# A change to a kernel

A Trainium2 kernel in raw Bass. Each change is traced through the code before it is run; then its result is given, and at the end why.

## The inputs

From the reference program:

~~~python
D_MODEL = 1024
BATCH = 1
SEQ = 512
DEPTH = 2
GRID_W = 64
Q_BLOCK = 128
ROPE_THETA = 10000.0
EPS = 1e-6
GQA_HEADS = 8
GQA_KV_HEADS = 2
GQA_GROUP = GQA_HEADS // GQA_KV_HEADS
GQA_HEAD_DIM = 64
GQA_WIDTH = GQA_HEADS * GQA_HEAD_DIM
GQA_KV_WIDTH = GQA_KV_HEADS * GQA_HEAD_DIM
MLA_HEADS = 8
MLA_Q_RANK = 256
MLA_KV_RANK = 128
MLA_NOPE_DIM = 64
MLA_ROPE_DIM = 32
MLA_V_DIM = 64
MLA_QK_DIM = MLA_NOPE_DIM + MLA_ROPE_DIM
MLA_WIDTH = MLA_HEADS * MLA_V_DIM
MIX_WIDTH = GQA_WIDTH + MLA_WIDTH
IN_SIZES = (GQA_WIDTH, GQA_KV_WIDTH, GQA_KV_WIDTH, MLA_Q_RANK, MLA_KV_RANK + MLA_ROPE_DIM)
IN_WIDTH = sum(IN_SIZES)
IN_OFFSETS = tuple(int(v) for v in np.cumsum(IN_SIZES)[:-1])
MEM_TOKENS = 256
MEM_HEADS = 4
MEM_HEAD_DIM = 128
MEM_WIDTH = MEM_HEADS * MEM_HEAD_DIM
N_EXPERTS = 16
EXPERT_FF = 512
EC_CAPACITY_FACTOR = 2
CHUNK = 64
D_MIX = D_MODEL
A_WIDTH = D_MIX // 4
A_HEADS = 4
A_HEAD_DIM = A_WIDTH // A_HEADS
A_BLOCK = 128
POOL_WINDOWS = (2, 4, 8, 16)
def setup_inputs(seed=0):
    out = dict(first_inputs(seed))
    for name, value in second_inputs(seed + 1).items():
        if name != "x":
            out[name + "_2"] = value
    return out
def setup_inputs(seed=0):
    import zlib
    import numpy as np
    out = dict(_drawn_inputs(seed))
    spreads = {}
    factors = {'ln_mem': 7.04, 'ln_mem_kv': 4.555, 'a_vnorm_g_2': 4.468, 'conv_b_2': 2.714}
    for name, (base, spread) in spreads.items():
        noise = np.random.default_rng([zlib.crc32(name.encode()), seed]).standard_normal(out[name].shape)
        drawn = base * np.exp(spread * noise) if base else spread * noise
        out[name] = __import__('jax').numpy.asarray(drawn.astype(out[name].dtype))
    for name, factor in factors.items():
        out[name] = (out[name] * factor).astype(out[name].dtype)
    return out
~~~

## The kernel

This version passes the check below. Parts that the changes do not touch are left out, as marked.

~~~python
from contextlib import ExitStack
import concourse.bass as bass
from concourse import mybir
F32 = mybir.dt.float32
F32R = mybir.dt.float32r
ALU = mybir.AluOpType
ACT = mybir.ActivationFunctionType
AX = mybir.AxisListType
EPS = 1e-6
KB = 1024
NT = 4
D = 1024
NSTAGE = 6
NW = 3
LAG = 5
NS = 39
N1 = 13
V1 = dict(ln_mix=(0, 8), ln_mem=(8, 8), ln_mem_kv=(16, 8), ln_ffn=(24, 8), qn=(32, 1), kn=(33, 1),
          mla_q=(34, 2), mla_kv=(36, 1), on=(37, 8))
NV1 = 45
V2 = dict(norm1=(0, 8), a_vnorm=(8, 2), b_scale=(10, 2), c_norm=(12, 4), norm2=(16, 8),
          conv_w=(24, 132), conv_b=(156, 44))
NV2 = 200
# ... lines 24 to 30 stand in the diff
    def __init__(self, sem, step=1):
        self.sem, self.step, self.n, self.val, self.strict = sem, step, 0, {}, False
    def mark(self, *keys):
        self.n += self.step
        for k in keys:
            self.val[k] = self.n
        return self.sem, self.step
    def point(self, *key):
        self.val[key] = self.n
    def at(self, *key):
        assert not self.strict or key in self.val, key
        return self.sem, self.val.get(key, 0)
    def free(self, b, n):
        return self.sem, self.val.get(("free", b, n), 0)
class Queue:
    def __init__(self, eng):
        self.eng, self.seen = eng, {}
    def wait_ge(self, sem, value):
        if self.seen.get(id(sem), 0) < value:
            self.eng.wait_ge(sem, value)
            self.seen[id(sem)] = value
class Dry:
    def same(self, *a, **k):
        return self
    matmul = transpose = activation = tensor_tensor = tensor_scalar = scalar_tensor_tensor = same
    tensor_copy = tensor_reduce = reciprocal = max = match_replace = tensor_tensor_scan = same
# ... lines 57 to 63 stand in the diff
OSQ = {4: 0, 0: 1, 1: 2, 2: 3, 3: 2, 5: 3, 6: 2, 7: 3}
OSQ_PAST = {3: 1, 5: 2, 6: 3, 7: 5}
OSQ_ADD = {1: 0, 2: 0, 3: 0, 5: 4, 6: 4}
OSQ_SUM = {3: (0, 3), 6: (4, 6), 7: (7, None)}
def place(i):
    if N1 <= i < N1 + 3:
        return NS + i - N1
    return i if i < N1 else (i - 3) % NS
class Order:
    def __init__(self):
# ... lines 74 to 76 left out
        self.cur = self.loaded = self.split = 0
        self.limit = NCH
# ... lines 79 to 82 left out
    def do(self, *step):
        self.steps.append(step)
    def take(self):
        b = min((b for b in self.banks if not b["held"]), key=lambda b: b["since"])
        b["held"] = True
        b["n"] += 1
        return b["i"], b["n"] - 1
    def drop(self, u):
        b = self.banks[u[0]]
        assert b["held"] and b["n"] - 1 == u[1]
        self.turn += 1
        b["held"], b["since"] = False, self.turn
# ... lines 95 to 104 left out
    def load(self, after=None):
        i = self.loaded
        if i >= min(NCH, self.limit):
            return
        self.loaded += 1
        self.do("load", i, after)
    def route_split(self, l):
        i = self.split
        assert i >= NW and i - NW in self.rel
        while self.loaded <= i:
            self.load()
        self.split += 1
        self.do("wroute", l, i)
        self.load()
    def do_split(self):
        i = self.split
        if i in ROUTE:
            return False
        if i >= min(NCH, self.limit) or (i >= NW and i - NW not in self.rel):
            return False
        while self.loaded <= i:
            self.load()
        self.split += 1
        if i in KROPE:
            self.do("wkrope", KROPE.index(i), i)
            self.load()
# ... lines 131 to 136 left out
        self.load()
        return True
    def half_split(self, l, h):
        i = self.split
        self.do("wlo_half", l, i, h)
        if h:
            self.split += 1
            self.load()
# ... lines 145 to 148 left out
    def chunk(self, ahead=2):
        i = self.cur
        self.cur += 1
# ... lines 152 to 156 left out
    def fm(self, src, ns, N=512):
        i = self.chunk()
        u = self.take()
        self.do("fm", i, u, src, N)
# ... lines 161 to 164 left out
    def tm(self, src, K, ntile, out, before={}):
        us = [self.take() for _ in range(ntile)]
        for c in range(K // 2):
            if c in before:
                before[c]()
            i = self.chunk()
            for m in range(ntile):
                if (c, m) in before:
                    before[c, m]()
                last = c == K // 2 - 1
                self.do("tm", i, us[m], src, c, m, last, m == ntile - 1)
                if last:
                    out(m, us[m], i)
            self.rel.add(i)
# ... lines 179 to 183 left out
    def om(self, src, K, h, out, before={}):
# ... lines 185 to 197 left out
    def residual(self, ns):
        def go(f, u, key):
            self.do("add", (ns,), f, u, key)
# ... lines 201 to 211 left out
    def scale(self, ns, between=lambda: None):
        if ns == 6:
            self.do("nstat6", self.u6)
            self.drop(self.u6)
        elif ns:
            u = self.take()
            self.do("nstat", ns, u)
            self.drop(u)
        between()
        for part in ((0, 1) if ns == 6 else (0,)):
            u = self.take()
            self.do("nturn", ns, u, part)
            self.drop(u)
    def head(self, ns, s, scaled=True):
# ... lines 226 to 238 left out
        self.scale(ns, third)
# ... lines 240 to 306 left out
    def att_sums(self, l, p):
# ... lines 308 to 312 left out
        def sums():
# ... lines 314 to 316 left out
            self.do("osum", l, p, u)
# ... lines 318 to 335 left out
    def mixer(self, l):
# ... lines 337 to 339 left out
        ns = 3 * l
# ... lines 341 to 440 left out
        self.attention("mix", l, 8, 2, 512, between)
        self.do("point", "attended", l)
        self.do("mem_load", l)
        def rows():
            self.tick()
            self.do("mem_rows", l)
        self.om(("y", l), 8, 0, self.residual(3 * l + 1), {(0, 1): self.tick, 1: self.tick, (1, 2): rows, 3: self.flush})
        self.om(("y", l), 8, 1, self.residual(3 * l + 1),
                {c: lambda c=c: self.feat(("memkv", l), 2, 4 * c - 4) for c in (1, 2)})
# ... lines 450 to 473 stand in the diff
            self.do("mem_q", l, j, u, i)
            self.drop(u)
        def scores(d):
            u = self.take()
            self.do("mscores", l, d, u)
            self.drop(u)
        def turn_p(d):
            u = self.take()
            self.do("mturn", l, d, u)
# ... lines 483 to 494 left out
        scores(1)
        share(0)
        share(1)
        query(2)
        turn_p(0)
        scores(2)
        turn_p(1)
        scores(3)
        share(2)
# ... lines 504 to 510 stand in the diff
        turn_p(3)
        scores(5)
        values(0)
        share(4)
        share(5)
        values(1)
        scores(6)
        turn_p(4)
        scores(7)
        self.do("point", "scored", l)
        for i in range(26, 29):
            self.do("eload", l, i, ("scored",))
# ... lines 523 to 528 left out
        def last():
            values(3)
            self.do("point", "mem_done", l)
            for i in range(29, 34):
                self.do("eload", l, i, ("mem_done",))
        self.om(("mo", l), 4, 0, self.residual(3 * l + 2), {(0, 1): lambda: turn_p(6), (0, 2): both, (0, 3): last})
        self.om(("mo", l), 4, 1, self.residual(3 * l + 2), {(1, 0): lambda: self.route_split(l)})
        assert self.split == self.limit
        for j in range(NSTAGE):
            self.do("eload", l, 3 + j, ("split", self.limit - NSTAGE + j))
        self.do("point", "mem_out", l)
        for j in range(34, 38):
            self.do("eload", l, j, ("mem_out",))
    def moe(self, l):
        self.do("point", "moe", l)
        n = 192
        self.eload, self.ecur = NS + 3, 0
        def used(i):
            if place(i) >= NS:
                return
            if self.eload < n:
                self.do("eload", l, self.eload, ("chunk", i))
                self.eload += 1
            elif 3 <= place(i) < 3 + NSTAGE:
                self.limit = NCH
                self.load(("echunk", l, i))
# ... lines 555 to 557 left out
        assert self.split == self.cur == self.limit
        self.do("point", "router", l)
        u2 = self.take()
        self.do("nstat", 3 * l + 2, u2)
        self.drop(u2)
        for j in range(16, 22):
            self.do("eload", l, j, ("router",))
# ... lines 565 to 575 left out
                self.drop(u)
                if half:
                    self.do("xstore", l, m)
            del parts[:k]
        xtok(1)
        self.do("exp", l)
        xtok(3)
        u = self.take()
        self.do("softmax1", l, u)
        xtok(len(parts))
# ... lines 586 to 591 stand in the diff
        self.drop(u2)
        u2 = self.take()
        self.do("count", l, u2)
        self.drop(u2)
        def choose(j):
            self.do("select", l, j)
            u = self.take()
            self.do("gate", l, j, u)
            self.drop(u)
            if j < 2:
# ... lines 602 to 663 left out
        self.do("eload", l, 41, ("fetched",))
# ... lines 665 to 691 left out
    def mixer2(self, l):
        s = ("mix2", l)
        self.do("point", "mixer2", l)
        ns = 6 + 2 * l
# ... lines 696 to 740 left out
        def intra(p, keys, then):
            for j in keys:
# ... lines 743 to 778 left out
        def vout(m, u, i):
# ... lines 780 to 786 left out
        self.tm(s, 8, NT, vout, {c: lambda c=c: between(c) for c in range(4)})
# ... lines 788 to 815 left out
    def ffn(self, l):
        s = ("ffn", l)
        ns = 7 + 2 * l
# ... lines 819 to 867 left out
        self.tm(("inner", l), 22, NT, close(0), {2 * m + 2: lambda m=m: turn(m) for m in range(NT)})
        self.tm(("inner", l), 22, NT, close(1))
        self.do("final", NT - 1)
    def whole(self):
        self.do("start")
        for _ in range(NSTAGE):
            self.load()
# ... lines 875 to 908 left out
        assert self.cur == NCH
# ... lines 910 to 914 left out
class Layout:
    def __init__(self, nc, ps, dram):
        self.ps, self.dram = ps, dram
        n = [0]
        def at(name, off, shape, dt=F32):
            n[0] += 1
            return nc.alloc_sbuf_tensor_at(f"{name}_{n[0]}", shape, dt, offset=B0 + off)
        def A(name, off, shape, dt=F32):
            return at(name, OA + off, shape, dt)
# ... lines 924 to 966 left out
        self.stage = [at(f"stage{i}", OST + 4 * KB * i, [128, 1024]) for i in range(NSTAGE)]
# ... lines 968 to 1001 left out
        self.kT = A("kT", 24 * KB, [128, 4, 256])
# ... lines 1003 to 1011 left out
        self.eT = [self.eT] * 6 + [at("hT6", OH + 8 * KB, [128, 4, 128]), self.eT]
        self.Yh = at("Yh", OH + 12 * KB, [128, 1024], F32R)
        self.row = at("row", OH + 28 * KB, [128, 8, 64])
        self.SelT = at("SelT", OH + 30 * KB, [128, 512], F32R)
        self.Sel = T("Sel", 4 * KB, [128, 4, 256], F32R)
        self.Yl = T("Yl", 4 * KB, [128, 1024], F32R)
        self.th = T("th", 8 * KB, [128, 512])
        early = [A(f"ws{i}", (64 + 4 * i) * KB, [128, 1024]) for i in range(6)]
        wa = [A(f"wa{i}", 4 * i * KB, [128, 1024]) for i in range(16)]
        wr = [at(f"wr{i}", OWH + 4 * KB * i, [128, 1024]) for i in range(6)]
# ... lines 1022 to 1029 stand in the diff
        self.upto = T("upto", 4 * KB, [128, 128])
        self.ones = T("ones", 4 * KB + 512, [128, 128])
        self.mask = T("mask", 5 * KB, [128, 4, 16])
        self.aff = T("aff", 10 * KB, [128, 4, 16])
        self.posT = T("posT", 10 * KB + 256, [128, 4, 16])
        self.lg = T("lg", 10 * KB + 512, [128, 4, 16])
        self.affr = T("affr", 10 * KB + 768, [128, 4, 8, 8], F32R)
        self.m8 = T("m8", 11 * KB + 768, [16, 8])
        self.lgT = T("lgT", 6 * KB, [128, 512])
        self.Ar = [[A(f"Ar{i}_{j}", 5 * KB * i + 2 * (0, 1024, 1792, 2304)[j], [128, 512 - 128 * j]) for j in range(4)]
# ... lines 1040 to 1064 left out
        for l in range(2):
# ... lines 1066 to 1069 left out
            self.acts["memkv", l] = acts_of(self.mTh, self.mTl, 8)
            self.acts["y", l] = acts_of(self.ygh, self.ygl, 4) + acts_of(self.y1h, self.y1l, 4)
            self.acts["inner", l] = acts_of(self.inh, self.inl, 22)
    def pair(self, kind, l, p, h):
        if kind == "mem":
            return [(self.qT[:, p, :], self.kT[:, p, :])], lambda kt: self.mV[:, kt, 128 * p:128 * p + 128]
# ... lines 1076 to 1080 left out
    def expert(self, l, i):
        wg, wu, wd = self.dram["wg"], self.dram["wu"], self.dram["wd"]
# ... lines 1083 to 1102 left out
VEC0 = {"mix": "ln_mix", "memkv": "ln_mem_kv", "mem": "ln_mem", "moe": "ln_ffn"}
# ... lines 1104 to 1106 left out
def gain(M, s, l, k):
    if (s, l) == ("mix2", 0):
        return M.lng1[:, k:k + 1]
    if s in VEC0:
        c = l * NV1 + V1[VEC0[s]][0] + k
    else:
        c = 2 * NV1 + l * NV2 + V2[{"mix2": "norm1", "ffn": "norm2"}[s]][0] + k
    return M.vecs[:, c:c + 1]
def vec1(M, l, n, k=0):
    c = l * NV1 + V1[n][0] + k
    return M.vecs[:, c:c + 1]
def vec2(M, l, n, k=0):
# ... lines 1119 to 1125 left out
def pe_program(eng, S, M, steps):
    q, pe = Queue(eng), eng
    def claim(u):
        b, n = u
        if n:
            q.wait_ge(*S.act.free(b, n - 1))
            q.wait_ge(*S.dve.free(b, n - 1))
        return M.ps[b]
# ... lines 1134 to 1145 left out
    for name, *a in steps:
# ... lines 1147 to 1193 left out
        elif name == "nstat":
# ... lines 1195 to 1204 left out
            t.then_inc(*S.pe.mark(("nstat", ns)))
        elif name == "nturn":
# ... lines 1207 to 1216 left out
            t.then_inc(*S.pe.mark(("nturn", ns, part)))
        elif name == "fm":
            i, u, src, N = a
            q.wait_ge(*S.whi.at("w", i))
            q.wait_ge(*S.wlo.at("w", i))
            o = claim(u)[:, 0:N]
# ... lines 1223 to 1275 left out
        elif name == "tm":
# ... lines 1277 to 1288 left out
            if last and lastm:
                t.then_inc(*S.pe.mark(("tm", i, m), ("w", i)))
            elif last:
                t.then_inc(*S.pe.mark(("tm", i, m)))
# ... lines 1293 to 1381 left out
            kind, l, n, u = a
            o = claim(u)
            Pr = M.Pr[kind][n % 4]
            q.wait_ge(*S.act.at("exp", kind, l, n))
            for kt in range(NKEY[kind] // 128):
                t = pe.transpose(o[:, kt * 128:(kt + 1) * 128], Pr[:, kt * 128:(kt + 1) * 128], M.ident)
            t.then_inc(*S.pe.mark(("turn_p", kind, l, n)))
        elif name == "mscores":
            l, d, u = a
# ... lines 1391 to 1397 stand in the diff
            t.then_inc(*S.pe.mark(("mscores", l, d)))
        elif name == "mturn":
            l, d, u = a
            o = claim(u)
            q.wait_ge(*S.dve.at("mshare", l, d))
            for kt in range(2):
                for i in range(2):
                    c = kt * 256 + i * 128
                    t = pe.transpose(o[:, c:c + 128], M.Pr["mem"][d % 2][:, i, kt * 128:(kt + 1) * 128], M.ident)
# ... lines 1407 to 1439 left out
        elif name == "osum":
# ... lines 1441 to 1452 left out
            t.then_inc(*S.pe.mark(("osum", l, p)))
# ... lines 1454 to 1456 left out
            q.wait_ge(*S.act.at("lgT", l))
            q.wait_ge(*S.dve.at("gsum"))
            for m in range(NT):
                t = pe.matmul(o[:, m * 16:(m + 1) * 16], M.lgT[:, m * 128:(m + 1) * 128], M.gsum[:, :], start=True, stop=True)
            t.then_inc(*S.pe.mark(("lg_turn", l)))
        elif name == "softmax1":
            l, u = a
            o = claim(u)
            q.wait_ge(*S.dve.at("aff", l))
# ... lines 1466 to 1475 stand in the diff
            for m in range(NT):
                t = pe.transpose(o[:, m * 16:(m + 1) * 16], M.work[:, m * 128:(m + 1) * 128], M.ident[0:16, 0:16])
            t.then_inc(*S.pe.mark(("work_turn", l)))
        elif name == "count":
            l, u = a
            o = claim(u)
            mask = M.mask[:, :, :].rearrange("p m e -> p (m e)")
            q.wait_ge(*S.dve.at("upto", l))
            q.wait_ge(*S.pool.at("ones", l))
# ... lines 1485 to 1531 left out
        elif name == "expert1":
# ... lines 1533 to 1536 left out
            for e in range(2):
                q.wait_ge(*S.slot[place(c + e)].at("e", l, c + e))
                w.append(M.slots[l][place(c + e)])
# ... lines 1540 to 1557 left out
        elif name == "expert2":
            l, j, k, hs, Y, c = a
            w = []
            for e in range(2):
                q.wait_ge(*S.slot[place(c + e)].at("e", l, c + e))
                w.append(M.slots[l][place(c + e)])
# ... lines 1564 to 1642 left out
def act_program(eng, S, M, steps):
    q, ac = Queue(eng), eng
    def copy(o, i, *keys, f=ACT.Copy, **kw):
        return ac.activation(o, i, f, **kw).then_inc(*S.act.mark(*keys))
    for name, *a in steps:
        if name == "point":
            S.act.point("point", *a)
        elif name == "start":
            ac.dma_start(M.c0[:, :], M.dram["c0"]).then_inc(*S.c0.mark(("c0",)))
# ... lines 1652 to 1654 left out
        elif name == "x_sq":
            m, = a
            q.wait_ge(*S.x_in[m].at("x_in"))
            ac.activation(M.xsq[:, m, :], M.xn[:, m, :], ACT.Square, scale=1.0 / 32.0,
# ... lines 1659 to 1664 left out
        elif name == "prep":
# ... lines 1666 to 1668 left out
            if src[0] != "moe":
                q.wait_ge(*S.vec.at("vec"))
                copy(M.acts[src][k][0], M.x[:, k, :], ("hi", src, k), scale=gain(M, *src, k))
            if ns == 0:
                continue
            if k > 1:
                q.wait_ge(*(S.pe if ns == 6 else S.pool).at("nacc", ns, k - 2 if ns == 6 else max(k - 2, 1)))
            copy(M.nsq[k % 2][:, :], M.x[:, k, :], ("nsq", ns, k), f=ACT.Square)
        elif name == "nturn":
            ns, u, part = a
            q.wait_ge(*S.pe.at("nturn", ns, part))
            copy((M.R0 if part else M.R[ns])[:, :], M.ps[u[0]][:, :], ("R", ns, part), ("free",) + u)
        elif name == "whi":
            i, = a
# ... lines 1683 to 1690 stand in the diff
        elif name == "whi_half":
            l, i, h = a
            c = slice(512 * h, 512 * h + 512)
            q.wait_ge(*S.stage[i % NSTAGE].at("load", i))
            q.wait_ge(*S.pe.at("w", i - NW))
            ac.activation(M.whi[i % NW][:, c], M.stage[i % NSTAGE][:, c], ACT.Copy).then_inc(*S.whi.mark(("w", i, h), ("w", i)))
        elif name == "feat":
            (s, l), us, ntile, k0 = a
            N = ntile * 128
            q.wait_ge(*S.pe.at("point", "attended", l))
            q.wait_ge(*S.dve.at("point", "attended", l))
            q.wait_ge(*S.pool.at("point", "attended", l))
# ... lines 1703 to 1708 stand in the diff
            b = M.ps[u[0]]
            ac.activation(b[:, :], M.xt[:, m, h * 512:(h + 1) * 512], ACT.Square, scale=1.0 / 32.0,
                          accum_out=M.st[:, 4 * h + m:4 * h + m + 1]).then_inc(
                *S.act.mark(("ss", 10, m, h), ("free",) + u))
        elif name == "final":
            m, = a
            q.wait_ge(*S.pool.at("scale", 10, m))
            q.wait_ge(*S.dve.at("closed", m))
            q.wait_ge(*S.pe.at("point", "closing", m))
            copy(M.xn[:, m, 0:512], M.xt[:, m, 0:512], ("final", m), scale=M.st[:, 8 + m:9 + m])
# ... lines 1719 to 1742 left out
        elif name == "head_hi":
# ... lines 1744 to 1748 left out
            else:
                copy(M.qs[2 * int(tile[1]) + g][r, :], M.raw[SLOT[tile]][r, :], ("qh", l, tile, g), ("heads", l, tile, g),
                     scale=64 ** -0.5)
# ... lines 1752 to 1759 left out
        elif name == "mq":
            l, h, u, i0, i1 = a
            q.wait_ge(*S.pe.at("mq", l, h))
            copy(M.mq[0:64, h, :], M.ps[u[0]][0:64, :], ("mq", l, h), ("free",) + u, scale=96 ** -0.5)
# ... lines 1764 to 1851 left out
        elif name == "mem_rows":
            l, = a
            for m in range(2):
                q.wait_ge(*S.mem_in[m].at("mem", l))
                ac.activation(M.mj[:, m, :], M.mx[:, m, :], ACT.Square, scale=1.0 / 32.0,
                              accum_out=M.st[:, 12 + m:13 + m]).then_inc(*S.act.mark(("mj", l, m)))
        elif name == "mem_k":
# ... lines 1859 to 1861 left out
            copy(M.kT[:, j, :], M.ps[u[0]][:, 0:256], ("mem_k", l, j), ("free",) + u)
        elif name == "mem_v":
            l, m, u, i = a
            q.wait_ge(*S.pe.at("tm", i, m))
            copy(M.mV[:, m, :], M.ps[u[0]][:, :], ("mem_v", l, m), ("free",) + u)
        elif name == "mem_q":
            l, j, u, i = a
            q.wait_ge(*S.dve.at("rs", i))
            copy(M.qT[:, j, :], M.ps[u[0]][:, :], ("mem_q", l, j), ("free",) + u, scale=128 ** -0.5)
        elif name == "logits":
# ... lines 1872 to 1877 stand in the diff
            copy(M.lg[:, :, :], M.lg[:, :, :], ("exp", l), f=ACT.Exp)
        elif name == "xtok":
            l, m, half, u = a
            q.wait_ge(*S.pe.at("xtok", l, m, half))
            q.wait_ge(*S.pe.at("point", "router", l))
            all_before(q, S, "moe", l)
            o = M.xtk[:, m, half * 512:half * 512 + 512].rearrange("p (c k r) -> p c k r", c=2, k=2)
            x = M.ps[u[0]][:, :].rearrange("p (c r k) -> p c k r", c=2, k=2)
            copy(o, x, ("xtok", l, m, half), ("free",) + u)
        elif name == "xstore":
# ... lines 1888 to 1890 left out
            ac.dma_start(M.dram["xrow"][l][m * 128:(m + 1) * 128, :], M.xtk[:, m, :]).then_inc(*S.xrow[m].mark(("xrow", l)))
        elif name == "xg":
            l, = a
            q.wait_ge(*S.pe.at("nstat", 3 * l + 2))
# ... lines 1895 to 1897 left out
        elif name == "gx":
# ... lines 1899 to 1901 left out
            for k, u in enumerate(us):
                q.wait_ge(*S.pe.at("gx", l, k))
                copy(M.xin[:, k, :], M.ps[u[0]][:, 0:128], ("gx", l, k), ("free",) + u,
                     scale=M.gperm[:, 8 * l + k:8 * l + k + 1])
        elif name == "xT":
# ... lines 1907 to 1911 left out
            for i in range(2 if j == 0 and h == 0 else 0, 4):
                k = 4 * h + i
                copy(M.xin[:, k, :], M.ps[u[0]][:, i * 128:(i + 1) * 128],
                     *((("xin", l, j, h), ("free",) + u) if i == 3 else ()), scale=M.gperm[:, 8 * l + k:8 * l + k + 1])
        elif name == "act":
# ... lines 1917 to 1921 left out
            copy(M.th[:, :], M.ps[G[0]][:, :], ("th", l, j), f=ACT.Tanh, scale=M.st[:, 168 + j:169 + j])
# ... lines 1923 to 1930 left out
        elif name == "yout":
# ... lines 1932 to 1936 left out
            copy(M.Yh[:, h * 512:(h + 1) * 512], M.ps[u[0]][:, :], ("Yh", l, j, h),
                 scale=M.st[:, 160 + j:161 + j])
# ... lines 1939 to 1952 left out
        elif name == "blend":
            l, j, u = a
            q.wait_ge(*S.pe.at("blend", l, j))
            copy(M.xb[j][:, 16:528], M.ps[u[0]][:, :], ("blend", l, j), ("free",) + u, scale=vec2(M, l, "b_scale", j))
        elif name == "V2":
            l, m, u, i = a
            q.wait_ge(*S.pe.at("tm", i, m))
            c = ROWS[6 + 2 * l] + m
            copy(M.V[:, m, :], M.ps[u[0]][:, :], ("V2", l, m), ("free",) + u, scale=M.st[:, c:c + 1])
# ... lines 1962 to 1993 left out
        elif name == "silu_g":
            l, j, u, i = a
            q.wait_ge(*S.dve.at("rs", i))
            copy(M.g[:, j, :], M.ps[u[0]][:, :], ("tanh_g", l, j), f=ACT.Tanh, scale=0.5)
# ... lines 1998 to 2003 left out
        elif name == "conv":
# ... lines 2005 to 2012 left out
            copy(M.t3[s + c][:, :], M.ps[u[0]][:, :], ("conv", l, j, c), f=ACT.Identity, bias=vec2(M, l, "conv_b", t),
                 scale=vec2(M, l, "conv_w", 88 + t))
        elif name == "taps":
            l, j, c, u = a
            if c == 0:
                s = 3 * (j % 2)
                q.wait_ge(*S.dve.at("conv", l, j, 0))
                copy(M.t3[s + 2][:, :], M.t3[s][:, :], ("tanh_f", l, j), f=ACT.Tanh, scale=0.5)
# ... lines 2021 to 2024 left out
def pool_program(eng, S, M, steps):
# ... lines 2026 to 2029 left out
    def power(o, n, *keys):
        after_own()
        gp.tensor_tensor(o, o, M.mhalf[:, 0:n], ALU.pow).then_inc(*S.pool.mark(*keys))
    q.wait_ge(*S.c0.at("c0"))
    q.wait_ge(*S.vec.at("vec"))
    for name, *a in steps:
# ... lines 2036 to 2043 left out
        elif name == "final":
            m, = a
            q.wait_ge(*S.dve.at("ss", 10, m))
            power(M.st[:, 8 + m:9 + m], 1, ("scale", 10, m))
# ... lines 2048 to 2057 left out
        elif name == "nstat0":
            q.wait_ge(*S.dve.at("nstat", 0))
            power(M.st[:, 0:4], 4, ("npow", 0))
        elif name == "nstat":
            ns, u = a
            q.wait_ge(*S.dve.at("nstat", ns))
# ... lines 2064 to 2120 left out
        elif name == "fetch":
# ... lines 2122 to 2128 left out
            gp.indirect_dma_start(M.xr[:, :], None, M.dram["xrow"][l][:, :],
                                  bass.IndirectOffsetOnAxis(M.idx[:, j:j + 1], 0)).then_inc(
                *S.xr.mark(("xr", l, j)))
        elif name == "m2_zero":
            l, = a
            q.wait_ge(*S.pe.at("nturn", 6 + 2 * l, int(l == 0)))
# ... lines 2135 to 2149 left out
def sp_program(eng, S, M, steps):
    q, sp = Queue(eng), eng
    for name, *a in steps:
        if name == "start":
            for m in range(NT):
                sp.dma_start(M.xn[:, m, :], M.dram["x"][m * 128:(m + 1) * 128, :]).then_inc(*S.x_in[m].mark(("x_in",)))
            sp.dma_start(M.vecs[:, :], M.dram["vecs"]).then_inc(*S.vec.mark(("vec",)))
        elif name == "load":
            i, after = a
            if i >= NSTAGE:
                q.wait_ge(*S.whi.at("w", i - NSTAGE))
# ... lines 2161 to 2167 stand in the diff
            sp.dma_start(M.lng[:, :], M.dram["fing"][0, 0:1, :].rearrange("a (k p) -> p (a k)", p=128),
                         allow_slow_non_contiguous=True).then_inc(
                *S.fing.mark(("fing", 0)))
        elif name == "mem_load":
            l, = a
            all_before(q, S, "attended", l)
            for m in range(2):
                sp.dma_start(M.mx[:, m, :], M.dram["mem"][m * 128:(m + 1) * 128, :]).then_inc(
                    *S.mem_in[m].mark(("mem", l)))
            if l == 0:
                for i in range(2):
                    c = i * NV1 + V1["ln_ffn"][0]
                    for half in range(2):
                        for k in range(2):
                            r, col = slice(64 * half, 64 * half + 64), 8 * i + k
                            sp.dma_start(M.gperm[r, col:col + 7:2], M.dram["vecs"][k::2, c + half:c + half + 7:2],
                                         allow_slow_non_contiguous=True).then_inc(*S.gperm.mark(("gperm",)))
        elif name == "mk_rope":
# ... lines 2186 to 2189 left out
            sp.dma_start(M.mk[64:128, 2 * p:2 * p + 2, :],
                         M.krope[64:128, :].unsqueeze(1).to_broadcast([64, 2, 512])).then_inc(*S.mk[p].mark(("mk", l)))
        elif name == "head_swap":
# ... lines 2193 to 2197 left out
            for r, o in QUARTERS:
                sp.dma_start(M.sq[s][r, :], M.raw[s][o, :]).then_inc(*S.swap[i % 2].mark(("head", l, tile)))
        elif name == "key_dup":
# ... lines 2201 to 2204 left out
            for t in (M.kh, M.kl):
                sp.dma_start(f(t[g][o, :]), f(t[g][r, :])).then_inc(*S.dup[g].mark(("dup", l)))
        elif name == "swap2":
            l, n = a
            x = (M.k if n % 2 else M.q)[:, n // 2, :]
            q.wait_ge(*S.act.at("qk", l, n))
            if n > 1:
                q.wait_ge(*S.dve.at("rot2", l, n - 2))
            for r, o in QUARTERS:
                sp.dma_start(M.rt[n % 2][r, :], x[o, :]).then_inc(*S.swap[n % 2].mark(("qk", l, n)))
# ... lines 2215 to 2224 stand in the diff
                q.wait_ge(*S.pe.at("gx", l, 1))
                q.wait_ge(*S.xr.at("xr", l, 0))
            elif after[0] == "stored":
                q.wait_ge(*S.act.at("xg", l, NT - 1))
                for m in range(NT):
                    q.wait_ge(*S.xrow[m].at("xrow", l))
            elif after[0] == "split":
                q.wait_ge(*S.whi.at("w", after[1]))
                q.wait_ge(*S.wlo.at("w", after[1]))
            elif after[0] == "chunk":
                q.wait_ge(*S.pe.at("e", l, after[1]))
            elif after[0] == "router":
                q.wait_ge(*S.pe.at("point", "router", l))
            s = place(i)
            sp.dma_start(M.slots[l][s][:, :], M.expert(l, i)).then_inc(*S.slot[s].mark(("e", l, i)))
        elif name == "rope_load":
            l, = a
            q.wait_ge(*S.pe.at("e", l, 171))
            for i, t in enumerate((M.cosg, M.sing)):
                sp.dma_start(t[:, :], M.dram[("rope1", "rope2")[l]][i]).then_inc(*S.rope.mark(("rope", l + 1)))
        elif name == "m2_load":
            l, = a
            all_before(q, S, "mixer2", l)
            s = M.dram["sgu"]
            sp.dma_start(M.sg[:, :, :], s[l, :, 0:512].rearrange("p (h t) -> p h t", h=4)).then_inc(
                *S.sgu[0].mark(("sgu", l)))
            sp.dma_start(M.bias[:, :, :], s[l, :, 512:768].rearrange("p (h t) -> p h t", h=2)).then_inc(
                *S.sgu[1].mark(("sgu", l)))
            sp.dma_start(M.bw[:, :, :], s[l, :, 768:1024].rearrange("p (h t) -> p h t", h=2)).then_inc(
                *S.sgu[2].mark(("sgu", l)))
            sp.dma_start(M.icnt[:, :, :], M.dram["pool"][:, 0:1024].rearrange("p (h t) -> p h t", h=2)).then_inc(
                *S.pool_in.mark(("pool", l)))
            sp.dma_start(M.dt[:, :, :], M.dram["dtab"]).then_inc(*S.dtab.mark(("dtab", l)))
        elif name == "fg_load":
            q.wait_ge(*S.act.at("hi", ("inner", 1), 21))
            q.wait_ge(*S.dve.at("lo", ("inner", 1), 21))
            sp.dma_start(M.fg[:, :], M.dram["fing"][1]).then_inc(*S.fing.mark(("fing", 1)))
        elif name == "final":
            m, = a
            for h, done in enumerate((S.act, S.dve)):
                c = slice(512 * h, 512 * h + 512)
                q.wait_ge(*done.at("final", m))
                sp.dma_start(M.dram["out"][m * 128:(m + 1) * 128, c], M.xn[:, m, c]).then_inc(*S.out[m].mark(("out",)))
# ... lines 2268 to 2270 left out
def dve_program(eng, S, M, steps):
    q, ve = Queue(eng), eng
    def tt(o, a, b, op, *keys):
        ve.tensor_tensor(o, a, b, op).then_inc(*S.dve.mark(*keys))
    def stt(o, a, s, b, op0, op1, *keys):
        ve.scalar_tensor_tensor(out=o, in0=a, scalar=s, in1=b, op0=op0, op1=op1).then_inc(*S.dve.mark(*keys))
    def ts(o, a, s1, op0, *keys, s2=None, op1=None):
        if op1 is None:
            ve.tensor_scalar(o, a, s1, None, op0).then_inc(*S.dve.mark(*keys))
        else:
            ve.tensor_scalar(o, a, s1, s2, op0, op1).then_inc(*S.dve.mark(*keys))
# ... lines 2282 to 2296 left out
    for name, *a in steps:
        if name == "point":
            S.dve.point("point", *a)
        elif name == "nstat0":
            q.wait_ge(*S.act.at("x_sq", NT - 1))
            ts(M.st[:, 0:4], M.st[:, 0:4], EPS, ALU.add, ("nstat", 0))
# ... lines 2303 to 2307 left out
        elif name == "low":
# ... lines 2309 to 2314 left out
            stt(lo, M.x[:, k, :], gain(M, *src, k), f(hi), ALU.mult, ALU.subtract, ("lo", src, k))
# ... lines 2316 to 2321 left out
        elif name == "nstat":
            ns, u = a
            q.wait_ge(*S.pe.at("nstat", ns))
            ts(M.st[:, 0:4], M.ps[u[0]][:, 0:4], 1.0 / 1024, ALU.mult, ("nstat", ns), ("free",) + u, s2=EPS, op1=ALU.add)
# ... lines 2326 to 2344 left out
            ve.tensor_reduce(M.ksel[:, 0:32], M.ident.rearrange("p (g e) -> p e g", g=4), AX.X, ALU.add).then_inc(*S.dve.mark())
            after_own()
            ve.tensor_copy(M.ksel[:, 32:48], M.ksel[:, 16:32]).then_inc(*S.dve.mark())
            ve.tensor_copy(M.ksel[:, 48:64], M.ksel[:, 0:16]).then_inc(*S.dve.mark(("ksel",)))
            tt(M.lng2[:, :, 1], M.lng[:, :], M.lng[:, :], ALU.mult)
            ve.memset(M.lng2[:, :, 0], 1.0).then_inc(*S.dve.mark(("lng",)))
        elif name == "wlo":
            i, = a
            q.wait_ge(*S.whi.at("w", i))
# ... lines 2354 to 2361 stand in the diff
            l, i = a
            q.wait_ge(*S.stage[i % NSTAGE].at("load", i))
            q.wait_ge(*S.pe.at("w", i - NW))
            c = l * NV1 + V1["ln_ffn" if name == "wroute" else "ln_mix"][0]
            ve.tensor_tensor(M.wrt[i % NW][:, :].rearrange("p (k e) -> p k e", k=8),
                             M.stage[i % NSTAGE][:, :].rearrange("p (k e) -> p k e", k=8)[:, :, 0:32],
                             M.vecs[:, c:c + 8].unsqueeze(2).to_broadcast([128, 8, 32]),
                             ALU.mult).then_inc(*S.wlo.mark(("w", i)))
        elif name == "wlo_half":
            l, i, h = a
            c = slice(512 * h, 512 * h + 512)
            q.wait_ge(*S.whi.at("w", i, h))
            ve.tensor_tensor(M.wlo[i % NW][:, c], M.stage[i % NSTAGE][:, c], f(M.whi[i % NW][:, c]),
                             ALU.subtract).then_inc(*S.wlo.mark(("w", i, h), ("w", i)))
        elif name == "feat":
            (s, l), us, ntile, k0 = a
            N = ntile * 128
# ... lines 2379 to 2384 stand in the diff
            ns, k, u, key = a
            q.wait_ge(*S.pe.at(*key))
            o = M.x[:, k, :]
            if ns == (7,):
                q.wait_ge(*S.dve.at("lnf", k))
            if ns[0] == "e" and ns[2] == 7:
                keys = [("x", 3 * ns[1] + 3, k)]
            else:
                keys = [("x",) + ns + (k,)]
            tt(o, o, M.ps[u[0]][:, :], ALU.add, ("free",) + u, *keys)
        elif name == "close":
            m, h, u, i = a
            q.wait_ge(*S.pe.at("tm", i, m))
# ... lines 2398 to 2413 left out
        elif name == "oscale":
            l, g, u = a
            q.wait_ge(*S.pe.at("osum", l, 4 * g + 3))
# ... lines 2417 to 2429 left out
        elif name == "lat":
# ... lines 2431 to 2433 left out
            for i, tile in enumerate(tiles):
# ... lines 2435 to 2438 left out
                keys = [("lat", l, t, i)]
                if i == len(tiles) - 1:
                    keys += [("lat", l, t), ("free",) + u]
                stt(M.tmp[i][:, :], M.raw[SLOT[tile]][:, :], vec1(M, l, "mla_q" if t == "cq" else "mla_kv", i),
                    M.ps[u[0]][:, :], ALU.mult, ALU.mult, *keys)
# ... lines 2444 to 2554 left out
        elif name == "y":
# ... lines 2556 to 2574 left out
            keys = [("y", l, g, j)]
            if g == 1 and j == 3:
                keys.append(("free",) + u)
            stt(M.tmp[j % 2][:, :], M.oT[:, POS["mix"][i], :], vec1(M, l, "on", i), rs, ALU.mult, ALU.mult, *keys)
# ... lines 2579 to 2614 left out
        elif name == "topk":
            l, u, u2 = a
            q.wait_ge(*S.pe.at("aff_turn", l))
            q.wait_ge(*S.pe.at("nstat", 3 * l + 2))
# ... lines 2619 to 2632 left out
            ts(M.mask[:, :, :], M.ps[u2[0]][:, 0:64].rearrange("p (m e) -> p m e", m=4), 0.0, ALU.is_lt, ("mask", l),
               ("free",) + u2)
# ... lines 2635 to 2664 left out
            ve.tensor_reduce(h, o[:, 4:6], AX.X, ALU.add).then_inc(*S.dve.mark(("free",) + u))
# ... lines 2666 to 2839 left out
        elif name == "final":
            m, = a
            q.wait_ge(*S.pool.at("scale", 10, m))
# ... lines 2843 to 2845 left out
def build(nc, x_in, mem_in, wpk, wg, wu, wd, vecs_in, c0_in, rope1_in, rope2_in, dtab_in, pool_in, sgu_in,
          fing_in, out):
    with ExitStack() as ctx:
        sems = []
        def signal(name, step=1):
            s = Signal(ctx.enter_context(nc.semaphore(name)), step)
            sems.append(s)
            return s
        S = Semaphores(signal)
# ... lines 2855 to 2860 stand in the diff
        for program in programs:
            program(Dry(), S, M, steps)
        for s in sems:
            s.n, s.strict = 0, True
        block = ctx.enter_context(nc.Block())
        @block.tensor
        def _(e):
            pe_program(e, S, M, steps)
        @block.scalar
# ... lines 2870 to 2880 left out
class Semaphores:
    def __init__(self, signal):
        self.pe, self.act, self.dve, self.pool = (signal(f"{e}_done") for e in ("pe", "act", "dve", "pool"))
        self.whi, self.wlo = signal("w_high"), signal("w_low")
        self.c0, self.vec = signal("const_in", 16), signal("vecs_in", 16)
        self.x_in = [signal(f"x_in{m}", 16) for m in range(NT)]
        self.out = [signal(f"out{m}", 16) for m in range(NT)]
        self.stage = [signal(f"stage_in{i}", 16) for i in range(NSTAGE)]
        self.slot = [signal(f"expert_in{i}", 16) for i in range(NS + 3)]
# ... lines 2890 to 2895 stand in the diff
        self.swap = [signal(f"swap_in{m}", 16) for m in range(2)]
        self.mem_in = [signal(f"mem_in{m}", 16) for m in range(2)]
        self.sgu = [signal(f"sgu_in{m}", 16) for m in range(3)]
        self.pool_in = signal("pool_in", 16)
def _consts(np):
    c0 = np.zeros((128, NC0), np.float32)
    c0[:, C_ID:C_ID + 128] = np.eye(128)
    R = np.zeros((128, 128), np.float32)
    for b in (0, 64):
# ... lines 2905 to 2943 left out
def kernel(**inputs):
# ... lines 2945 to 2948 left out
    I = {k: np.asarray(v) for k, v in inputs.items()}
# ... lines 2950 to 2984 left out
    wpk = np.stack(ch)
# ... lines 2986 to 3013 left out
    order = dict(x=I["x"][0], mem=I["mem"][0], wpk=wpk, wg=I["w_gate"], wu=I["w_up"], wd=I["w_down"],
# ... lines 3015 to 3017 left out
    for name, a in order.items():
        a = np.ascontiguousarray(a)
        arrays[f"in_{name}"] = a
        args.append(nc.dram_tensor(f"in_{name}", a.shape, _mybir.dt.from_np(a.dtype), kind="ExternalInput").ap())
    args.append(nc.dram_tensor("out_0", (512, 1024), F32, kind="ExternalOutput").ap())
# ... lines 3023 to 3025 left out
~~~

## The check

Each version is built for the chip and then run in the instruction-level simulator with its race detector on. The run must end, and the outputs must be finite and agree with the reference within bounds. A version can fail by a data race, a semaphore race, a deadlock, NaN or inf, wrong values, a read of memory that it has not written, or a refusal by the build. The simulator fills memory that was never written with NaN and refuses most reads of bytes that still belong to an earlier tile.

## Change 1, to the kernel above

~~~diff
--- before.py
+++ after.py
@@ -24,7 +24,11 @@
 NV = 2 * (NV1 + NV2)
 C_ID, C_RT, C_B64, C_ONE, C_IOTA, C_MH = 0, 128, 256, 258, 259, 323
 NC0 = 339
-NCH = 268
+NK1 = 3
+AHEAD = tuple(range(59, 59 + NK1))
+NCH = 268 - NK1
+ROWS_OF = [i for i in range(268) if i not in AHEAD]
+FIRST2 = 76 - NK1
 B0 = 16512
 OX, OH, OA, OST, OWH, OWL, OT, OC = (k * KB for k in (0, 16, 48, 136, 160, 172, 184, 196))
 class Signal:
@@ -57,7 +61,7 @@
     memset = dma_start = indirect_dma_start = wait_ge = then_inc = same
 SEQ = dict(mix=(4, 0, 1, 2, 3, 5, 6, 7), mem=(0, 1, 2, 3))
 POS = {kind: {p: i for i, p in enumerate(seq)} for kind, seq in SEQ.items()}
-ROUTE = (37, 75)
+ROUTE = (37, FIRST2 - 1)
 KROPE = (3, 41)
 DVE_TURN = (1, 3)
 EARLY = {0: ("k", 0), 1: ("k", 0), 2: ("q0", 0), 3: ("q0", 0), 4: ("q0", 1), 5: ("q0", 1), 6: ("k", 1), 7: ("k", 1)}
@@ -450,24 +454,35 @@
     def memory(self, l):
         self.do("point", "memory", l)
         self.do("early", l)
-        self.limit = self.cur + 17
+        self.limit = self.cur + (17 - NK1 if l else 17)
         ns = 3 * l + 1
         def key(j):
             i, u = self.fm(("memkv", l), None, 256)
             self.do("mem_k", l, j, u, i)
             self.drop(u)
-        key(0)
-        key(1)
+        def nstat():
+            u = self.take()
+            self.do("nstat", ns, u)
+            self.drop(u)
+        def nturn():
+            u = self.take()
+            self.do("nturn", ns, u, 0)
+            self.drop(u)
         def keys():
             key(2)
             key(3)
-        self.scale(ns, keys)
+        if l:
+            key(3)
+        else:
+            key(0)
+            key(1)
+            self.scale(ns, keys)
         def vout(m, u, i):
             self.do("mem_v", l, m, u, i)
             self.drop(u)
-        self.tm(("memkv", l), 8, 2, vout)
+        self.tm(("memkv", l), 8, 2, vout, {1: nstat, 3: nturn} if l else {})
         self.do("point", "mem_kv", l)
-        for i in range(22, 26):
+        for i in range(22, 26) if l else (22, 23, 10, 11):
             self.do("eload", l, i, ("mem_kv",))
         def query(j):
             i, u = self.fm(("mem", l), ns)
@@ -504,7 +519,7 @@
         share(3)
         query(3)
         self.do("point", "queried", l)
-        for i in (13, 38, 39, 40):
+        for i in (13, 38, 39, 40) if l else (13, 1, 2, 9):
             self.do("eload", l, i, ("queried",))
         turn_p(2)
         scores(4)
@@ -586,6 +601,13 @@
         self.do("xg", l)
         for j in range(14, 16):
             self.do("eload", l, j, ("stored",))
+        if l == 0:
+            for j in range(NK1):
+                u2 = self.take()
+                self.do("key_ahead", j, u2)
+                self.drop(u2)
+            for i in (24, 25, 38, 39, 40):
+                self.do("eload", l, i, ("key_ahead",))
         u2 = self.take()
         self.do("topk", l, u, u2)
         self.drop(u)
@@ -1022,8 +1044,13 @@
         wt = [at(f"wt{i}", OH + (16 + 4 * i) * KB, [128, 1024]) for i in range(3)] + [T("wt3", 0, [128, 1024])]
         wh = [at(f"wh{i}", OH + o * KB, [128, 1024]) for i, o in enumerate((28, 12, 4))]
         ws = at("ws6", OC + 1408, [128, 1024])
-        self.slots = [early[0:3] + [self.stage[(38 * (l + 1) + i) % NSTAGE] for i in range(NSTAGE)] + early[3:] + [ws] +
+        self.slots = [early[0:3] + [self.stage[((38, FIRST2)[l] + i) % NSTAGE] for i in range(NSTAGE)] + early[3:] + [ws] +
                       wr + wa[12:] + wa[4:12] + wa[0:4] + wt + wh for l in range(2)]
+        s = self.slots[0]
+        for i, j in ((1, 35), (2, 36), (9, 37), (10, 21), (11, 22)):
+            s[i], s[j] = s[j], s[i]
+        self.kw = [s[i] for i in (35, 36, 37)]
+        self.mT1 = A("mT1", 80 * KB, [128, 8, 256])
         xg = [T("xg0", 0, [128, 2, 256]), T("xg1", 8 * KB, [128, 2, 256])]
         self.xg = [xg[m // 2][:, m % 2, :] for m in range(NT)]
         self.work = T("work", 2 * KB, [16, 512])
@@ -1391,7 +1418,10 @@
             p, qd = divmod(d, 2)
             o = claim(u)
             q.wait_ge(*S.act.at("mem_q", l, p))
-            q.wait_ge(*S.act.at("mem_k", l, p))
+            if l and p < NK1:
+                q.wait_ge(*S.key_in.at("keys"))
+            else:
+                q.wait_ge(*S.act.at("mem_k", l, p))
             for i in range(2):
                 c = qd * 256 + i * 128
                 t = pe.matmul(o[:, i * 256:(i + 1) * 256], M.qT[:, p, c:c + 128], M.kT[:, p, :], start=True, stop=True)
@@ -1466,10 +1496,18 @@
             for m in range(NT):
                 t = pe.transpose(o[0:16, m * 128:(m + 1) * 128], M.aff[:, m, :], M.ident)
             t.then_inc(*S.pe.mark(("aff_turn", l)))
+        elif name == "key_ahead":
+            j, u = a
+            o = claim(u)[:, 0:256]
+            q.wait_ge(*S.key_w[j].at("key_w"))
+            for k in range(8):
+                q.wait_ge(*S.act.at("feat_ahead", k))
+                t = pe.matmul(o, M.kw[j][:, k * 128:(k + 1) * 128], M.mT1[:, k, :], start=k == 0, stop=k == 7)
+            t.then_inc(*S.pe.mark(("key_ahead", j)))
         elif name == "topk":
             l, u, u2 = a
             o = claim(u2)
-            for r in range(7):
+            for r in range(7 if l else 0):
                 q.wait_ge(*S.dve.at("round", l, r))
                 warm(o, 5)
             q.wait_ge(*S.dve.at("topk", l))
@@ -1683,8 +1721,8 @@
             q.wait_ge(*S.stage[i % NSTAGE].at("load", i))
             if i >= NW:
                 q.wait_ge(*S.pe.at("w", i - NW))
-            if i in (38, 76):
-                q.wait_ge(*S.pe.at("e", i // 38 - 1, 177))
+            if i in (38, FIRST2):
+                q.wait_ge(*S.pe.at("e", int(i > 38), 177))
             ac.activation(M.whi[i % NW][:, :], M.stage[i % NSTAGE][:, :], ACT.Copy).then_inc(*S.whi.mark(("w", i)))
         elif name in ("wroute", "wkrope"):
             S.whi.point("w", a[1])
@@ -1703,6 +1741,10 @@
             for k, u in enumerate(us, k0):
                 q.wait_ge(*S.pe.at("feat", s, l, k))
                 copy(M.acts[s, l][k][0][:, 0:N], M.ps[u[0]][:, 0:N], ("hi", (s, l), k), scale=gain(M, s, l, k))
+                if l == 0:
+                    q.wait_ge(*S.pe.at("osum", l, 7))
+                    q.wait_ge(*S.dve.at("y", l, 0, 3))
+                    copy(M.mT1[:, k, :], M.ps[u[0]][:, 0:N], ("feat_ahead", k), scale=gain(M, s, 1, k))
         elif name == "close":
             m, h, u, i = a
             q.wait_ge(*S.dve.at("close", m, h))
@@ -1872,6 +1914,10 @@
             l, u, i = a
             q.wait_ge(*S.pe.at("fm", i))
             copy(M.lgT[:, :], M.ps[u[0]][:, :], ("lgT", l), ("free",) + u)
+        elif name == "key_ahead":
+            j, u = a
+            q.wait_ge(*S.pe.at("key_ahead", j))
+            copy(M.kw[j][:, 0:256], M.ps[u[0]][:, 0:256], ("key_ahead", j), ("free",) + u)
         elif name == "exp":
             l, = a
             q.wait_ge(*S.dve.at("lg", l))
@@ -2161,7 +2207,7 @@
                 q.wait_ge(*S.wlo.at("w", i - NSTAGE))
             if after:
                 q.wait_ge(*S.pe.at("e", *after[1:]))
-            sp.dma_start(M.stage[i % NSTAGE][:, :], M.dram["wpk"][i]).then_inc(*S.stage[i % NSTAGE].mark(("load", i)))
+            sp.dma_start(M.stage[i % NSTAGE][:, :], M.dram["wpk"][ROWS_OF[i]]).then_inc(*S.stage[i % NSTAGE].mark(("load", i)))
         elif name == "start2":
             for i, t in enumerate((M.cosg, M.sing, M.mcs)):
                 sp.dma_start(t[:, :], M.dram["rope1"][i]).then_inc(*S.rope.mark(("rope", 0)))
@@ -2215,10 +2261,24 @@
         elif name == "early":
             l, = a
             all_before(q, S, "memory", l)
-            for i in (0, 1, 2, 9, 10, 11, 12):
+            for j in range(NK1):
+                if l:
+                    sp.dma_start(M.kT[:, j, :], M.dram["kmem"][:, 256 * j:256 * j + 256]).then_inc(
+                        *S.key_in.mark(("keys",)))
+                else:
+                    sp.dma_start(M.kw[j][:, :], M.dram["wpk"][AHEAD[j]]).then_inc(*S.key_w[j].mark(("key_w",)))
+            for i in (0, 1, 2, 9, 10, 11, 12) if l else (0, 12):
                 sp.dma_start(M.slots[l][i][:, :], M.expert(l, i)).then_inc(*S.slot[i].mark(("e", l, i)))
+        elif name == "key_ahead":
+            j, u = a
+            q.wait_ge(*S.act.at("key_ahead", j))
+            sp.dma_start(M.dram["kmem"][:, 256 * j:256 * j + 256], M.kw[j][:, 0:256]).then_inc(*S.key_out.mark(("key_out",)))
         elif name == "eload":
             l, i, after = a
+            if after[0] == "key_ahead":
+                q.wait_ge(*S.pe.at("key_ahead", NK1 - 1))
+                if i > 37:
+                    q.wait_ge(*S.key_out.at("key_out"))
             if after[0] in ("mem_kv", "queried", "scored", "mem_done", "mem_out"):
                 q.wait_ge(*S.pe.at("point", after[0], l))
             elif after[0] == "fetched":
@@ -2354,8 +2414,8 @@
             q.wait_ge(*S.stage[i % NSTAGE].at("load", i))
             if i >= NW:
                 q.wait_ge(*S.pe.at("w", i - NW))
-            if i in (38, 76):
-                q.wait_ge(*S.pe.at("e", i // 38 - 1, 177))
+            if i in (38, FIRST2):
+                q.wait_ge(*S.pe.at("e", int(i > 38), 177))
             ve.tensor_tensor(M.wlo[i % NW][:, :], M.stage[i % NSTAGE][:, :], f(M.whi[i % NW][:, :]),
                              ALU.subtract).then_inc(*S.wlo.mark(("w", i)))
         elif name in ("wroute", "wkrope"):
@@ -2379,6 +2439,8 @@
             for k, u in enumerate(us, k0):
                 hi, lo = M.acts[s, l][k]
                 q.wait_ge(*S.act.at("hi", (s, l), k))
+                if l == 0:
+                    q.wait_ge(*S.act.at("feat_ahead", k))
                 stt(lo[:, 0:N], M.ps[u[0]][:, 0:N], gain(M, s, l, k), f(hi[:, 0:N]), ALU.mult, ALU.subtract,
                     ("lo", (s, l), k), ("free",) + u)
         elif name == "add":
@@ -2855,6 +2917,7 @@
         ps = [ctx.enter_context(nc.psum_tensor(f"ps{i}", [128, 512], F32)) for i in range(8)]
         M = Layout(nc, ps, dict(x=x_in, mem=mem_in, wpk=wpk, wg=wg, wu=wu, wd=wd, vecs=vecs_in, c0=c0_in, rope1=rope1_in,
                                 rope2=rope2_in, dtab=dtab_in, pool=pool_in, sgu=sgu_in, fing=fing_in, out=out,
+                                kmem=nc.dram_tensor("kmem", (128, 256 * NK1), F32, kind="Internal").ap(),
                                 xrow=[nc.dram_tensor(f"xrow{l}", (512, D), F32, kind="Internal").ap() for l in range(2)]))
         steps = Order().whole()
         programs = (pe_program, act_program, dve_program, pool_program, sp_program)
@@ -2890,6 +2953,8 @@
         self.xrow = [signal(f"rows_out{m}", 16) for m in range(NT)]
         self.xr = signal("rows_in", 16)
         self.gperm = signal("gains_in", 16)
+        self.key_w = [signal(f"key_weights{j}", 16) for j in range(NK1)]
+        self.key_out, self.key_in = signal("keys_out", 16), signal("keys_in", 16)
         self.rope, self.fing, self.dtab = signal("rope_in", 16), signal("fing_in", 16), signal("dtab_in", 16)
         self.mk = [signal(f"key_rope{p}", 16) for p in range(4)]
         self.dup = [signal(f"key_dup{g}", 16) for g in range(2)]
~~~

### Trace

1. Hunks in order.
 - Constants: `NCH = 265`, `AHEAD = (59, 60, 61)`, `ROWS_OF`, `FIRST2 = 73`, `ROUTE = (37, 72)`.
 - `memory`: for l=1 only `key(3)` is computed, and `nstat`/`nturn` move inside `tm`; the limit becomes `cur + 14`.
 - Eload lists for l=0: (22,23,10,11), (13,1,2,9), then (24,25,38,39,40) after three `key_ahead` steps.
 - Layout: the stage mapping uses `FIRST2`; slots 1/35, 2/36, 9/37, 10/21, 11/22 are swapped in `slots[0]`; new `kw` and `mT1`.
 - PE: `mscores` waits on `key_in`; new `key_ahead`; `warm` rounds dropped for l=0.
 - ACT: 76 becomes `FIRST2`; `feat` also writes `mT1`; `key_ahead` copies out.
 - SP: `ROWS_OF[i]`, `early`, `key_ahead`, `eload`.
 - DVE: `FIRST2`, and a wait on `feat_ahead`.
 - `kmem` in DRAM and five semaphores.

2. Chunk numbering. Does 59 to 61 name layer 1's keys 0 to 2? Layer 0 ends at row 37, and its memory block takes the last 17 rows, so keys are 21 to 24. With stride 38 layer 1's keys are 59 to 62. Chunk 59 now reads `ROWS_OF[59]` = 62, the weights for `key(3)`. The last row is `ROWS_OF[264]` = 267. Layer 1's limit is 59+14 = 73, and its router is 72 = `ROUTE[1]`. KROPE 41 lies below 59 and is unmoved.

3. Stage slots for l=1. `("split", limit - 6 + j)` covers chunks 67 to 72; 67 % 6 = 1, and slot 3 is `stage[73 % 6]` = stage 1. The last pair is 72 % 6 = 0 and (73+5) % 6 = 0. For l=0, 32 % 6 = 38 % 6 = 2. The guard for chunks 38 and 73 gives `int(i > 38)` = 0 and 1, the proper expert layers. These agree.

4. Slot places. The list is early 0-2, stage 3-8, early 9-11, ws6 12, wr 13-18, wa12-15 19-22, wa4-11 23-30, wa0-3 31-34, wt 35-38, wh 39-41. After swapping, places 1, 2, 9 are wt0-2; 10, 11 are wa14, wa15; 35-37 are ws1-3 (A+68, 72, 76 KB); 21, 22 are ws4, ws5 (A+80, 84 KB). `mT1` is 8 KB at A+80, exactly ws4 plus ws5, and `kw` is ws1-3.

5. Does any l=0 load land early? Old `mem_kv` loads 22-25 had places 19-22, wa12-15. New loads 22, 23, 10, 11 have places 19, 20, 10, 11: the same four pieces. Old `queried` loads 38-40 filled wt0-2; new 1, 2, 9 fill the same. Loads 24, 25 (ws4, ws5, over `mT1`) wait for `("key_ahead", 2)` on PE, the last reader of `mT1`. Loads 38-40 (over `kw`) also wait for all three stores through `key_out`, since i > 37.

6. Are the swapped pieces freed in time at the end of layer 0? Slots 10, 11 last held chunks 169, 170; ws4 and ws5 now hold chunks 180 and 181. `rope_load` goes after `("e", l, 171)`. Would it overwrite ws4? Chunk 171 has place 168 % 39 = 12, which is ws6, a 4 KB piece at OC+1408, matching two [128,512] fp32 tables of 2 KB each. The declarations of `cosg` and `sing` are left out. The sizes and that chunk point to ws6, which is not swapped; no printed line puts them in A+80. The next-layer wait on chunk 177 is place 18, wr5, also unswapped.

7. `mT1` writes. `feat` runs in the second half of `om`, with k0 = 0 then 4, so k = 0..7 are all written, 256 columns each. The gain is layer 1's `ln_mem_kv`. The memory source is the same `dram["mem"]` for both layers. Is A+80 still live at that time? ACT adds waits for `osum` 7 and `y` (0,3). It has also waited for PE `feat`, issued after the first half of `om`; the Trainium skill on TensorE states that matmuls complete in program order. The declarations of what else lies there are left out, so nothing further is asserted.

8. PSUM in `feat`. ACT reads the bank twice, then DVE reads it. DVE waits for `feat_ahead` k before `stt`, and only DVE marks it free, so two engines do not meet in a bank, which the Trainium skill on PSUM calls an error. `Queue.seen` keeps the higher wait.

9. `key_ahead`. The SP `early` step loads rows 59-61 into `kw[j]` after `all_before`, each with its own semaphore reaching 16. PE waits on that and on `feat_ahead` k for k = 0..7, then runs eight fp32 matmuls, [128,128] by [128,256], start at k=0, stop at k=7. 256 columns fit one bank. ACT waits for PE, then overwrites `kw[j][:, 0:256]`, whose readers have finished. SP waits for ACT, then stores. The bank is freed by ACT; DVE has no mark, so its free wait is 0.

10. Shared DMA counts. `key_out` gets 16 three times; its only wait is for 48, after the third mark on SP. The Trainium skill on DMA warns about intermediate counts with transfers in flight; none is waited for. `key_in` likewise ends at 48, and the PE pass takes 48 from the dry pass because the key is kept in `val`.

11. `kmem` reads for l=1 are issued by SP after its layer-0 wait for 48. They write `kT[:, 0:3]` following `all_before("memory")`, while ACT writes only `kT[:, 3]`. `mscores` waits `key_in` for p < 3 and `mem_k` for p = 3, which `key(3)` marks.

12. Is there a cycle? PE `key_ahead` needs `kw` from `early` and ACT `feat`, both earlier steps. SP's eload 24 needs PE 2; 38 needs the stores just issued. Expert chunks consuming 24 and 38 come later in steps. Each extra bank is dropped at once, and `u` stays held as before.

13. Layer 1's `tm` calls `nstat` before chunk 1 and `nturn` before chunk 3, holding two output banks plus one. The queries follow both. The removed `warm` rounds fed no result; PE still waits `("topk", l)` before its transposes, and the mask bank is claimed as before. Five semaphores join a set below the 256 on the core, of which some are reserved.

14. Weighing. The riskiest new access is the early write of `mT1` at A+80, covered by `q.wait_ge(*S.pe.at("osum", l, 7))`, the `y` wait and the PE `feat` wait; the later reuse closes with the PE `key_ahead` wait. Residual doubt rests on left-out placements. The printed arithmetic is consistent throughout, so the forecast is that it ends with right values.

Verdict before the run: it passes the check (chance of passing: 83 in 100).

### Result

The version passed the check. It also gave the right result on a Trainium2 chip.

## Why change 1 passed

A near version failed with a data race:

~~~text
PsumBankConflict: PSUM bank conflict (core 0): DVE READ(ps6) and the earlier Activation READ(ps6) both use PSUM bank 6, partitions 0-31, and nothing orders them: the earlier instruction is Activation instruction #214 and engine DVE is only synchronized with Activation instructions through #213.
Prior Instruction I-12262 : ACT Activation out=[dt.float32@mT1_154_202_set:[[2048, 128], [1, 256]]] in=[dt.float32@ps6_set:[[512, 128], [1, 256]], 0, dt.float32@vecs_10_58_set+61:[[490, 128], [1, 1]], 0] func=ActivationFunctionType.Copy  update:S[act_done]++1
[cut]
~~~

From that version to this one:

~~~diff
--- before.py
+++ after.py
@@ -1745,5 +1745,5 @@
                     q.wait_ge(*S.pe.at("osum", l, 7))
                     q.wait_ge(*S.dve.at("y", l, 0, 3))
-                    copy(M.mT1[:, k, :], M.ps[u[0]][:, 0:N], ("feat_ahead", k), ("free",) + u, scale=gain(M, s, 1, k))
+                    copy(M.mT1[:, k, :], M.ps[u[0]][:, 0:N], ("feat_ahead", k), scale=gain(M, s, 1, k))
         elif name == "close":
             m, h, u, i = a
@@ -2440,4 +2440,6 @@
                 hi, lo = M.acts[s, l][k]
                 q.wait_ge(*S.act.at("hi", (s, l), k))
+                if l == 0:
+                    q.wait_ge(*S.act.at("feat_ahead", k))
                 stt(lo[:, 0:N], M.ps[u[0]][:, 0:N], gain(M, s, l, k), f(hi[:, 0:N]), ALU.mult, ALU.subtract,
                     ("lo", (s, l), k), ("free",) + u)
~~~

For l == 0 each `feat` bank now has three readers: ACT's `hi` copy, ACT's new copy into `mT1`, and DVE's `stt`. The case could break most easily between the last two. DVE's older wait, `S.act.at("hi", (s, l), k)`, is met one ACT instruction too early. What keeps it right is `q.wait_ge(*S.act.at("feat_ahead", k))` before `stt`.

The near version lacked that line. Its message names a DVE read of ps6 against the ACT read that writes `mT1`. DVE is synchronized only through ACT instruction #213, and the copy is #214, just past the `hi` copy. The near version did put `("free",) + u` on the new copy, but that mark is waited on by PE's `claim` of the bank's next use, not by DVE.

With the wait in place, DVE's own `free` mark comes after both ACT reads, so dropping ACT's mark is safe.

The deciding rule is in the message and in the Trainium skill's PSUM page: two engines on one bank and 32-partition quadrant must be ordered, reads against reads included. The skill measured ScalarE and VectorE reads colliding on trn2, with mostly wrong data. The near version on a chip: not run.

The trace in hindsight. Step 8 decided it: it names the two ACT reads, DVE's wait on `feat_ahead` and the single `free` mark. Step 14 ranked the `mT1` placement at A+80 as riskier than the bank order.

Steps 6 and 7 rest partly on left-out declarations (`cosg`, `sing`, whatever else lies at A+80). Step 13 rests on the left-out body of `warm`, and step 12 on moe steps left out. The pass settles these doubts for the checker, and the right result on a Trainium2 chip agrees with it.

To carry over. When a second ACT read of a PSUM bank is added ahead of a DVE read of the same bank, check that what DVE waits for covers that later ACT instruction, not only the earlier one; a `free` mark orders only the bank's next claimant.
